# A change to a kernel

A Trainium2 kernel in raw Bass. Each change is traced through the code before it is run; then its result is given, and at the end why.

## The inputs

From the reference program:

~~~python
D_MODEL = 1024
BATCH = 1
SEQ = 512
DEPTH = 2
GRID_W = 64
CTX_LEN = 256
N_MIXERS = 3
RMS_EPS = 1e-6
CONV_WIDTH = 3
HGRN_HEADS = 8
HGRN_HEAD_DIM = D_MODEL // HGRN_HEADS
HGRN_CHUNK = 32
S5_GROUP = 16
S5_GROUPS = D_MODEL // S5_GROUP
S5_STATE = 64
S5_MIN_STEP = 1e-3
S5_MAX_STEP = 1e-1
S5_CLIP = 1e-4
PEER_HEADS = 8
PEER_NKEYS = 128
PEER_EXPERTS = PEER_NKEYS * PEER_NKEYS
PEER_QDIM = 256
PEER_HALF = PEER_QDIM // 2
PEER_TOPK = 16
PEER_BLOCK = 128
PEER_V_SCALE = 0.5
kernel_name = 'hybrid_conv_hgrn2_s5_peer_dit'
_drawn_inputs = setup_inputs
def setup_inputs(seed: int = 0) -> dict:
    key = jax.random.key(seed)
    ks = iter(jax.random.split(key, 40))
    nrm = lambda shape, scale: scale * jax.random.normal(next(ks), shape, jnp.float32)
    n_a, n_b, n_c = (_n_layers_of(kk) for kk in range(N_MIXERS))
    D = D_MODEL
    inv = D ** -0.5
    G, P, GC = S5_GROUPS, S5_STATE, S5_GROUP
    lam_im0 = math.pi * jnp.arange(P, dtype=jnp.float32)
    return {
        'x': nrm((BATCH, SEQ, D), 1.0),
        'c': nrm((BATCH, D), 1.0),
        'ctx': nrm((BATCH, CTX_LEN, D), 1.0),
        'c_ctx': nrm((D,), 1.0),
        'ada_w': nrm((DEPTH, D, 6 * D), 0.5 * inv),
        'ada_b': nrm((DEPTH, 6 * D), 0.02),
        'norm1_g': 1.0 + nrm((DEPTH, D), 0.02),
        'norm2_g': 1.0 + nrm((DEPTH, D), 0.02),
        'conv_w_in': nrm((n_a, D, 3 * D), inv),
        'conv_k': nrm((n_a, CONV_WIDTH, D), CONV_WIDTH ** -0.5),
        'conv_w_out': nrm((n_a, D, D), inv),
        'hgrn_w_in': nrm((n_b, D, 5 * D), inv),
        'hgrn_lb': nrm((DEPTH, 2, D), 0.1),
        'hgrn_norm_g': 1.0 + nrm((n_b, D), 0.02),
        'hgrn_w_out': nrm((n_b, D, D), inv),
        's5_lambda_re': -0.5 + nrm((n_c, 2, G, P), 0.01),
        's5_lambda_im': lam_im0 + nrm((n_c, 2, G, P), 0.01),
        's5_log_step': jax.random.uniform(next(ks), (n_c, 2, G), jnp.float32, math.log(S5_MIN_STEP), math.log(S5_MAX_STEP)),
        's5_b_re': nrm((n_c, G, P, GC), (2 * GC) ** -0.5),
        's5_b_im': nrm((n_c, G, P, GC), (2 * GC) ** -0.5),
        's5_c_re': nrm((n_c, 2, G, GC, P), (2 * P) ** -0.5),
        's5_c_im': nrm((n_c, 2, G, GC, P), (2 * P) ** -0.5),
        's5_d': nrm((n_c, D), 1.0),
        's5_w_glu': nrm((n_c, D, 2 * D), inv),
        'peer_w_q': nrm((DEPTH, D, PEER_HEADS * PEER_QDIM), inv),
        'peer_keys': nrm((DEPTH, PEER_HEADS, 2, PEER_NKEYS, PEER_HALF), PEER_HALF ** -0.5),
        'peer_u': nrm((DEPTH, PEER_EXPERTS, D), inv),
        'peer_v': nrm((DEPTH, PEER_EXPERTS, D), PEER_V_SCALE),
        'final_g': 1.0 + nrm((D,), 0.02),
    }
def setup_inputs(seed=0):
    import zlib
    import numpy as np
    out = dict(_drawn_inputs(seed))
    spreads = {}
    factors = {'ctx': 8.0,
     'c_ctx': 8.0,
     'norm1_g': 2.881,
     'norm2_g': 26.456,
     'hgrn_lb': 8.0,
     'hgrn_norm_g': 42.514,
     'final_g': 2.717}
    for name, (base, spread) in spreads.items():
        noise = np.random.default_rng([zlib.crc32(name.encode()), seed]).standard_normal(out[name].shape)
        drawn = base * np.exp(spread * noise) if base else spread * noise
        out[name] = __import__('jax').numpy.asarray(drawn.astype(out[name].dtype))
    for name, factor in factors.items():
        out[name] = (out[name] * factor).astype(out[name].dtype)
    return out
~~~

## The kernel

This version passes the check below. Parts that the changes do not touch are left out, as marked.

~~~python
from contextlib import ExitStack
import concourse.bass as bass
from concourse import mybir
from concourse.alu_op_type import AluOpType as ALU
ACT = mybir.ActivationFunctionType
AX = mybir.AxisListType
F32 = mybir.dt.float32
F32R = mybir.dt.float32r
U32 = mybir.dt.uint32
P = 128
D = 1024
KC = D // P
SEQ, CTX = 512, 256
TOK = SEQ + CTX
GRID_W = 64
HEADS = 8
# ... lines 17 to 19 left out
CHUNK = 32
XCH = SEQ // CHUNK
CCH = CTX // CHUNK
NCH = XCH + CCH
EPS = 1e-6
LOWEST = -3.0e38
RAW = 4
SPLIT = 2
# ... lines 28 to 34 left out
class Trunk:
    def __init__(self, nc, ctx, a):
        self.nc, self.a = nc, a
        def sb(name, shape, dt=F32):
            return ctx.enter_context(nc.sbuf_tensor(name, shape, dt))
        def sem(name):
            return ctx.enter_context(nc.semaphore(name))
# ... lines 42 to 44 left out
        self.h_hi = sb("h_hi", [P, KC, TOK], F32R)
        self.h_lo = sb("h_lo", [P, KC, TOK], F32R)
# ... lines 47 to 49 left out
        self.ident = sb("ident", [P, P])
# ... lines 51 to 55 left out
        self.gains = sb("gains", [P, 6, KC])
        self.lb = sb("lb", [P, 2, 2, KC])
        self.psum = ctx.enter_context(nc.psum_tensor("psum", [P, 8, 512], F32))
        self.raw_in = [sem(f"raw_in{i}") for i in range(RAW)]
        self.raw_at = [0] * RAW
        self.hi_done = sem("w_hi_done")
        self.lo_done = sem("w_lo_done")
        self.tile_done = sem("tile_product_done")
        self.acc_free = [sem(f"acc_free{x}") for x in range(2)]
        self.settled = sem("settled")
        self.tiles = 0
# ... lines 67 to 77 left out
    def settle(self, eng):
        eng.sem_inc(self.settled, 1)
# ... lines 80 to 82 left out
    def hi(self, act, i, slot, s, turn):
        act.wait_ge(self.raw_in[slot], turn * 16 + (self.raw_at[slot] + 16))
        act.wait_ge(self.tile_done, i + (self.tiles + 1))
        act.activation(self.w_hi[:, s, :], self.raw[:, slot, :], ACT.Copy).then_inc(self.hi_done, 1)
    def lo(self, pool, i, slot, s):
        pool.wait_ge(self.hi_done, i + (self.tiles + 1))
        pool.tensor_tensor(self.w_lo[:, s, :], self.raw[:, slot, :], self.w_hi[:, s, :].bitcast(F32),
                           ALU.subtract).then_inc(self.lo_done, 1)
    def product(self, pe, i, s, tokens, hi, lo, ks=range(KC)):
        if ks[0] == 0:
            pe.wait_ge(self.lo_done, i + (self.tiles + RAW + 1))
            pe.wait_ge(self.acc_free[s], i // 2 + (self.tiles // 2 + 1))
        for k in ks:
            wh = self.w_hi[:, s, k * P:(k + 1) * P]
            wl = self.w_lo[:, s, k * P:(k + 1) * P]
            for n, (t0, w) in enumerate(halves(tokens)):
                out = self.psum[:, 2 * s + n, 0:w]
                pe.matmul(out, wh, hi[:, k, t0:t0 + w], start=(k == 0), stop=False)
                pe.matmul(out, wh, lo[:, k, t0:t0 + w], start=False, stop=False)
                last = pe.matmul(out, wl, hi[:, k, t0:t0 + w], start=False, stop=(k == KC - 1))
        if ks[-1] == KC - 1:
            last.then_inc(self.tile_done, 1)
    def wait_product(self, eng, i):
        eng.wait_ge(self.tile_done, i + (self.tiles + SPLIT + 1))
    def acc(self, s, tokens):
        hv = halves(tokens)
        return self.psum[:, 2 * s:2 * s + len(hv), 0:hv[0][1]]
# ... lines 110 to 113 left out
def split_tokens(ap, tokens):
    return ap.rearrange("p (h w) -> p h w", h=len(halves(tokens)))
def stage_setup(t):
    nc, a = t.nc, t.a
    with ExitStack() as ctx:
        sb = lambda n, s, d=F32: ctx.enter_context(nc.sbuf_tensor(n, s, d))
# ... lines 120 to 134 left out
        with nc.Block() as block:
# ... lines 136 to 173 left out
            def _(pe):
# ... lines 175 to 181 left out
                with pe.Fori(0, 2 * N // 6) as q:
                    for i in range(6):
                        pe.wait_ge(aw_in[i % 3], q * 32 + 16 * (i // 3 + 1))
                        pe.wait_ge(row_out, q * 6 + (i + 1))
                        for k in range(KC):
                            last = pe.matmul(t.psum[0:2, i % 2, :], scond[:, k, :], aw[:, i % 3, k, :],
# ... lines 188 to 191 left out
                for layer in range(2):
                    for j in range(48):
                        last = pe.transpose(t.psum[:, 2 + layer, 2 * j:2 * j + 2],
# ... lines 195 to 231 left out
def stage_norm(t, layer, n, tokens):
# ... lines 233 to 237 left out
    with ExitStack() as ctx:
        sb = lambda nm, s, d=F32: ctx.enter_context(nc.sbuf_tensor(nm + tag, s, d))
# ... lines 240 to 246 left out
        xn_done, hf_done, hi_done, lo_done = (t.sem(s + tag) for s in ("xn_", "hf_", "hi_", "lo_"))
        stored = t.sem("stored" + tag) if final else None
        with nc.Block() as block:
            @block.scalar
            def _(act):
# ... lines 252 to 260 left out
                for k in range(KC):
# ... lines 262 to 264 left out
                    for t0, w, c in segs:
                        at = 24 * n + k
                        last = act.activation(hf[:, k % 2, t0:t0 + w], xn[:, k % 2, t0:t0 + w], ACT.Identity,
# ... lines 268 to 273 left out
            def _(pe):
                for k in range(KC):
                    pe.wait_ge(sq_done, k + 1)
                    for i, (t0, w) in enumerate(hv):
                        last = pe.matmul(t.psum[:, i, 0:w], t.ones[:], sq[:, k % 2, t0:t0 + w],
# ... lines 279 to 308 left out
def stage_conv(t, y_hi, y_lo):
    nc = t.nc
    T = TOK
    n = 3 * KC
    BODY = 12
    with ExitStack() as ctx:
        sb = lambda nm, s, d=F32: ctx.enter_context(nc.sbuf_tensor(nm, s, d))
# ... lines 316 to 322 left out
        y_done, yhi_done, ylo_done = t.sem("y_done"), t.sem("yhi_done"), t.sem("ylo_done")
        STEPS = 5
        with nc.Block() as block:
# ... lines 326 to 343 left out
            def _(act):
                def evac(q, i):
                    m = i // 3
                    c = q * (BODY // 3) + m
                    if i % 3 == 0:
                        t.wait_product(act, q * BODY + i)
                        act.wait_ge(z_done, c + 1)
                        act.activation(split_tokens(gc[:], T), t.acc(i % SPLIT, T), ACT.Copy).then_inc(gc_done, 1)
                        act.wait_ge(gc_done, c + 1)
                        act.sem_inc(t.acc_free[i % SPLIT], 1)
                    if i % 3 == 2:
                        act.wait_ge(y_done, c + 1)
                        act.activation(y_hi[:, bass.ds(c, 1), :].rearrange("p a n -> p (a n)"), y[:],
                                       ACT.Copy).then_inc(yhi_done, 1)
# ... lines 358 to 364 left out
            def _(dve):
# ... lines 366 to 368 left out
                with dve.Fori(0, n // BODY) as q:
                    for m in range(BODY // 3):
# ... lines 371 to 374 left out
                        dve.tensor_tensor(split_tokens(z[:], T), split_tokens(gc[:], T),
                                          t.acc((i + 1) % SPLIT, T), ALU.mult).then_inc(z_done, 1)
                        dve.wait_ge(z_done, c + 2)
                        dve.sem_inc(t.acc_free[(i + 1) % SPLIT], 1)
                        kk = kern[:, bass.ds(c, 1), :].rearrange("p a n -> p (a n)")
                        dve.tensor_scalar(zc[:], z[:], kk[:, 1:2], None, ALU.mult).then_inc(conv_step, 1)
                        s = 1
                        for tap in (0, 2):
                            dve.wait_ge(conv_step, c * STEPS + s)
                            for t0, rows, w in conv_rows():
                                zr = z[:, t0:t0 + rows * w].rearrange("p (r w) -> p r w", w=w)
                                cr = zc[:, t0:t0 + rows * w].rearrange("p (r w) -> p r w", w=w)
                                src = zr[:, :, 0:w - 1] if tap == 0 else zr[:, :, 1:w]
                                dst = cr[:, :, 1:w] if tap == 0 else cr[:, :, 0:w - 1]
                                dve.scalar_tensor_tensor(out=dst, in0=src, scalar=kk[:, tap:tap + 1], in1=dst,
                                                         op0=ALU.mult, op1=ALU.add).then_inc(conv_step, 1)
# ... lines 391 to 394 left out
                        dve.tensor_tensor(split_tokens(y[:], T), split_tokens(zc[:], T),
                                          t.acc((i + 2) % SPLIT, T), ALU.mult).then_inc(y_done, 1)
                        dve.wait_ge(y_done, c + 1)
                        dve.sem_inc(t.acc_free[(i + 2) % SPLIT], 1)
# ... lines 399 to 404 left out
def stage_mix_out(t, layer, w_name, tokens, y_hi, y_lo):
    nc = t.nc
    segs = [(0, SEQ, 0)] + ([(SEQ, CTX, 1)] if tokens == TOK else [])
    with ExitStack() as ctx:
        tmp = ctx.enter_context(nc.sbuf_tensor(f"mix{layer}", [P, 2, tokens], F32))
        copied, added = t.sem(f"mix_copied{layer}"), t.sem(f"mix_added{layer}")
        with nc.Block() as block:
# ... lines 412 to 424 left out
            def _(act):
                def evac(i):
                    t.wait_product(act, i)
                    if i >= 2:
                        act.wait_ge(added, len(segs) * (i - 1))
                    act.activation(split_tokens(tmp[:, i % 2], tokens), t.acc(i % SPLIT, tokens),
                                   ACT.Copy).then_inc(copied, 1)
                    act.wait_ge(copied, i + 1)
                    act.sem_inc(t.acc_free[i % SPLIT], 1)
# ... lines 434 to 449 left out
def stage_rank(t, layer, tokens, top, top_i):
    nc = t.nc
    blocks = tokens // P
    n, BODY = LISTS, 4
    tag = f"r{layer}"
    with ExitStack() as ctx:
        sb = lambda nm, s, d=F32: ctx.enter_context(nc.sbuf_tensor(nm + tag, s, d))
# ... lines 457 to 465 left out
        with nc.Block() as block:
# ... lines 467 to 479 left out
            def _(pe):
                pe.wait_ge(k_in, 16)
                def scores(c, i):
                    pe.wait_ge(q_done, c + 1)
                    pe.wait_ge(s_done, c + 1)
                    for b in range(blocks):
                        last = pe.matmul(score_bank(b), qT[:, i % 2, b * P:(b + 1) * P],
                                         keys[:, bass.ds(c, 1), :].rearrange("p a n -> p (a n)"),
                                         start=True, stop=True)
                    last.then_inc(s_mm, 1)
# ... lines 490 to 499 left out
            def _(act):
                act.sem_inc(s_done, 1)
                act.sem_inc(taken, 2)
                def query(c, i):
                    t.wait_product(act, c)
                    act.wait_ge(s_mm, c + 1)
                    act.activation(split_tokens(qT[:, i % 2], tokens), t.acc(i % SPLIT, tokens),
                                   ACT.Copy).then_inc(q_done, 1)
                    act.wait_ge(q_done, c + 1)
                    act.sem_inc(t.acc_free[i % SPLIT], 1)
                def score(c, i):
                    act.wait_ge(s_mm, c + 3)
                    act.wait_ge(taken, c + 1)
                    for h in range(0, blocks, 4):
                        m = min(4, blocks - h)
                        last = act.activation(sc[:, i % 2, h:h + m], t.psum[:, 4 + h // 4, 0:m * P].rearrange(
                            "p (b k) -> p b k", k=P), ACT.Copy)
                        last.then_inc(s_cp, 1)
# ... lines 518 to 534 left out
            def _(dve):
                with dve.Fori(0, n // BODY) as q:
                    for i in range(BODY):
# ... lines 538 to 560 left out
                        dst = lambda x: x[:, :, bass.ds(c, 1), :].rearrange("p b a k -> p b (a k)")
                        dve.tensor_copy(dst(top), t8[:, s].rearrange("p b a k -> p b (a k)")).then_inc(taken_v, 1)
                        dve.tensor_copy(dst(top_i), i8[:, s].rearrange("p b a k -> p b (a k)")).then_inc(taken_v, 1)
# ... lines 564 to 566 left out
def stage_gates(t, layer, tokens, top, top_i, g_dram, act_dram):
# ... lines 568 to 573 left out
    with ExitStack() as ctx:
        sb = lambda nm, s, d=F32: ctx.enter_context(nc.sbuf_tensor(nm + tag, s, d))
# ... lines 576 to 596 left out
        with nc.Block() as block:
            @block.vector
            def _(dve):
# ... lines 600 to 602 left out
                with dve.Fori(0, blocks) as b:
# ... lines 604 to 612 left out
                    for part in range(2):
                        o = 8 * part
                        t.settle(dve)
                        for h in range(HEADS):
                            last = dve.max(best[:, h, o:o + 8], flat(h))
                        step(last)
                        t.settle(dve)
                        for h in range(HEADS):
                            last = dve.max_index(pos[:, h, o:o + 8], best[:, h, o:o + 8], flat(h))
                        step(last)
                        if part == 0:
                            t.settle(dve)
                            for h in range(HEADS):
                                last = dve.match_replace(flat(h), best[:, h, 0:8], flat(h), LOWEST)
# ... lines 627 to 651 left out
                    for q in range(P // 8):
                        for u in range(2):
                            dve.wait_ge(g_mm, b * (P // 4) + q * 2 + (u + 1))
                            for r in range(4 * u, 4 * u + 4):
                                col = lambda c: selT[:, c, q * 8 + r:q * 8 + r + 1]
                                dve.tensor_scalar(oi[:, r], t.iota[:], col(0), None, ALU.is_equal)
                                last = dve.tensor_scalar(oj[:, r], t.iota[:], col(1), col(2), ALU.is_equal, ALU.mult)
                            last.then_inc(oh_ready, 1)
                assert n[0] == DV, n
            @block.tensor
            def _(pe):
                pe.sem_inc(g_cp, 2)
                up = lambda c, i, ks=range(KC): t.product(pe, c, i % SPLIT, tokens, t.h_hi, t.h_lo, ks)
                with pe.Fori(0, blocks) as b:
# ... lines 666 to 669 left out
                    for c in range(3):
                        last = pe.transpose(t.psum[:, 6, c * P:(c + 1) * P], sel[:, c], t.ident[:])
                    last.then_inc(sel_T, 1)
                    for i in range(PRE, AHEAD):
                        for k in range(KC):
# ... lines 675 to 677 left out
                            for r in range(4):
                                last = pe.matmul(t.psum[:, 4 + u, r * P:(r + 1) * P], oi[:, 4 * u + r],
                                                 oj[:, 4 * u + r], start=True, stop=True)
                            last.then_inc(g_mm, 1)
                            up(b * AHEAD + i, i, [k])
            @block.scalar
            def _(act):
                for x in range(2):
                    act.sem_inc(stored[x], 16)
                def ahead(b, i):
# ... lines 688 to 693 left out
                    act.sem_inc(t.acc_free[i % SPLIT], 1)
# ... lines 695 to 699 left out
                with act.Fori(0, blocks) as b:
# ... lines 701 to 705 left out
                    for s in range(STAGES):
                        act.wait_ge(stored[s % 2], b * (16 * STAGES // 2) + 16 * (s // 2 + 1))
                        with act.Fori(0, STEPS_S) as q:
                            for u in range(2):
                                act.wait_ge(g_mm, b * (P // 4) + q * 2 + (s * (STAGE_T // 4) + u + 3))
                                act.activation(stage[:, s % 2, :, bass.ds(q * 8 + 4 * u, 4)],
                                               t.psum[:, 4 + u, :].rearrange("p (t j) -> p j t", j=NKEYS),
                                               ACT.Copy).then_inc(g_cp, 1)
# ... lines 714 to 746 left out
def stage_experts(t, layer, tokens, g_dram, act_dram):
    nc = t.nc
    T = tokens
# ... lines 750 to 753 left out
    R = AHEAD * tokens // P
    QR = R // QUAD
    with ExitStack() as ctx:
        sb = lambda nm, s, d=F32: ctx.enter_context(nc.sbuf_tensor(nm + tag, s, d))
# ... lines 758 to 768 left out
        v_in = [t.sem(f"v_in{x}{tag}") for x in range(2)]
        vhi_done, vlo_done, out_mm, out_free, pair_done = (
            t.sem(x + tag) for x in ("vhi_done", "vlo_done", "out_mm", "out_free", "pair_done"))
        with nc.Block() as block:
            @block.sync
            def _(sp):
# ... lines 775 to 778 left out
                def quad(q, stored, more):
# ... lines 780 to 783 left out
                    for i in range(QUAD):
# ... lines 785 to 792 left out
                        sp.dma_start(vr[:, i % 2, :], t.a[f"peer_v{layer}"][bass.ds(c, 1)].rearrange(
                            "a p n -> p (a n)")).then_inc(v_in[i % 2], 16)
# ... lines 795 to 818 left out
            def _(pe):
                def pair(p, odd):
                    pe.wait_ge(alo_done, p * 2 + 2)
                    pe.wait_ge(vlo_done, p * 2 + 4)
                    for m in range(NT):
                        d, (t0, w, _) = m // len(segs), segs[m % len(segs)]
                        pe.wait_ge(out_free, p * NT + (m + 1))
                        for j in range(2):
                            sl = 2 * odd + j
# ... lines 828 to 831 left out
                            last = pe.matmul(out, vl, a_hi[:, sl, t0:t0 + w], start=False, stop=(j == 1))
                        last.then_inc(out_mm, 1)
# ... lines 834 to 852 left out
            def _(act):
                def chunk(c, i, stored, turn):
                    if not stored:
# ... lines 856 to 860 left out
                        act.sem_inc(t.acc_free[i % SPLIT], 1)
                    if turn is not None:
                        t.hi(act, c + SPLIT, (i + SPLIT) % RAW, i % SPLIT, turn)
                    act.wait_ge(v_in[i % 2], vturn(c, i))
                    act.wait_ge(pair_done, turn_q * 2 + (i // 2 + 1))
                    act.activation(v_hi[:, i, :], vr[:, i % 2, :], ACT.Copy).then_inc(vhi_done, 1)
                    act.wait_ge(gated, c + 6)
                    act.activation(a_hi[:, i, :], act_f[:, i % 2], ACT.Copy).then_inc(ahi_done, 1)
# ... lines 869 to 883 left out
            def _(dve):
                def chunk(q, i, stored):
# ... lines 886 to 894 left out
                    dve.tensor_tensor(a, a, g, ALU.mult).then_inc(gated, 1)
# ... lines 896 to 899 left out
                def gather(p, part=None):
                    for m in range(NT) if part is None else range(part * NT // 2, (part + 1) * NT // 2):
# ... lines 902 to 904 left out
                        dve.scalar_tensor_tensor(out=x, in0=t.psum[:, 4 + m % 4, 0:w],
                                                 scalar=t.mod[:, layer, cond, 40 + d:41 + d], in1=x,
                                                 op0=ALU.mult, op1=ALU.add).then_inc(out_free, 1)
# ... lines 908 to 919 left out
                with dve.Fori(QR, n // QUAD) as q:
# ... lines 921 to 925 left out
        t.end_stage(n, RAW)
def stage_hgrn(t, y):
    nc = t.nc
    n, PER, BODY, N_RAW = 5 * HEADS, 5, 10, 2
    LAYER = 1
    MID = (CHUNK // 2, CHUNK - 1 - CHUNK // 2)
    LAST = (CHUNK - 1, 0)
    ORDER = ([XCH + c for c in range(CCH)] + list(range(XCH)),
             [XCH + CCH - 1 - c for c in range(CCH)] + [XCH - 1 - c for c in range(XCH)])
    KV = [(s, d) for s in range(NCH - 1) for d in range(2)]
    ROWS = P // CHUNK
    KVG = [KV[i:i + 2 * ROWS] for i in range(0, len(KV), 2 * ROWS)]
    BLOCK = [[ORDER[d][ROWS * x] // ROWS for x in range(NCH // ROWS)] for d in range(2)]
    BLK = TOK // P
    with ExitStack() as ctx:
        sb = lambda nm, s, d=F32: ctx.enter_context(nc.sbuf_tensor(nm, s, d))
        f = [sb(f"f{d}", [P, TOK]) for d in range(2)]
        kk = [sb(f"kk{d}", [P, TOK]) for d in range(2)]
        b = [sb(f"b{d}", [P, TOK]) for d in range(2)]
        e = [sb(f"e{d}", [P, TOK]) for d in range(2)]
        qm = [sb(f"qm{d}", [P, SEQ]) for d in range(2)]
        km = [sb(f"km{d}", [P, SEQ]) for d in range(2)]
# ... lines 948 to 954 stand in the diff
        probs = [sb(f"probs{d}", [P, SEQ]) for d in range(2)]
        same = [sb(f"same{d}", [P, P]) for d in range(2)]
        state = [t.raw[:, N_RAW:RAW].rearrange("p a (c x) -> p (a c) x", x=P), sb("state1", [P, XCH, P])]
        names = ("reset_done", "mask_done", "f_in", "v_in", "q_in", "z_in", "f_done", "k_done", "ln_done", "b_done",
                 "d1", "d1_exp", "m_done", "d2", "d2_exp", "kd_done", "b_exp", "qd_done", "dc_done",
# ... lines 960 to 965 stand in the diff
        osq = e[1][:, 0:SEQ]
        orn = b[0][:, 0:SEQ]
        ony = b[1][:, 0:SEQ]
        with nc.Block() as block:
            @block.sync
            def _(sp):
                with sp.Fori(0, n // BODY) as q:
                    for i in range(BODY):
                        t.load(sp, t.a["hgrn_w_in"][bass.ds(q * BODY + i, 1)].rearrange("a p n -> p (a n)"),
                               q * BODY + i, i % N_RAW, N_RAW, None)
            @block.gpsimd
            def _(pool):
                pool.memset(reset[:], 1.0).then_inc(S["reset_done"], 1)
                for d in range(2):
                    pool.memset(same[d][:], 1.0).then_inc(S["mask_done"], 1)
                    pool.memset(probs[d][:], 0.0).then_inc(S["reset_done"], 1)
                pool.wait_ge(S["reset_done"], 3)
                pool.memset(av(reset)[:, :, 0:1], 0.0).then_inc(S["reset_done"], 1)
                m = 2
                for d in range(2):
                    sv = same[d][:].rearrange("p (c l) -> p c l", l=CHUNK)
                    sign = 1 if d == 0 else -1
                    pool.wait_ge(S["mask_done"], m)
                    pool.affine_select(out=sv, in_=sv, compare_op=ALU.is_ge, fill=0.0, base=0,
                                       pattern=[[sign * CHUNK, P // CHUNK], [sign, CHUNK]],
                                       channel_multiplier=-sign).then_inc(S["mask_done"], 1)
                    m += 1
                    pool.wait_ge(S["mask_done"], m)
                    pool.affine_select(out=sv, in_=sv, compare_op=ALU.is_ge, fill=0.0,
                                       base=0 if d == 0 else CHUNK - 1,
                                       pattern=[[-sign * CHUNK, P // CHUNK], [0, CHUNK]],
# ... lines 997 to 1045 stand in the diff
                            last = pe.matmul(bank(2 * d + x % 2), kd_tok[d][:, g],
# ... lines 1047 to 1052 stand in the diff
                            sl = slice(g * P, (g + 1) * P)
                            pe.matmul(bank(3)[:, sl], v_tok[:, g], probs[d][:, sl],
                                      start=(d == 0 and g == 0), stop=False, skip_group_check=True)
                    pe.wait_ge(S["qd_done"], h * 2 + 2)
                    for d in range(2):
                        for c in range(XCH):
                            sl = slice(c * CHUNK, (c + 1) * CHUNK)
# ... lines 1060 to 1131 stand in the diff
                        dve.tensor_scalar(f[d][:], f[d][:], hs(t.lb[:, 1, d]), hs(t.lb[:, 0, d]), ALU.mult,
                                          ALU.add).then_inc(S["f_done"], 1)
                        dve.wait_ge(S["f_done"], h * 2 + d + 1)
                        dve.tensor_scalar(kk[d][:], f[d][:], -1.0, 1.0, ALU.mult, ALU.add).then_inc(S["k_done"], 1)
                    for d in range(2):
                        dve.wait_ge(S["ln_done"], h * 2 + d + 1)
                        w = slice(None) if d == 0 else slice(None, None, -1)
                        dve.tensor_tensor_scan(b[d][:, w], reset[:], f[d][:, w], 0.0, ALU.mult,
                                               ALU.add).then_inc(S["b_done"], 1)
                    dve.wait_ge(S["q_in"], h + 1)
                    for d in range(2):
                        dve.wait_ge(S["b_done"], h * 2 + d + 1)
                        dve.tensor_tensor(av(e[d]), bcl(av(b[d])[:, :, LAST[d]:LAST[d] + 1], NCH), av(b[d]),
                                          ALU.subtract).then_inc(S["d2"], 1)
                        dve.tensor_tensor(xv(qm[d]), xv(b[d]), bcl(xv(b[d])[:, :, MID[d]:MID[d] + 1], XCH),
                                          ALU.subtract).then_inc(S["d1"], 1)
                        dve.wait_ge(S["d1_exp"], h * 4 + 2 * d + 2)
                        dve.tensor_tensor(km[d][:], km[d][:], kk[d][:, 0:SEQ], ALU.mult).then_inc(S["m_done"], 1)
                        dve.tensor_tensor(qm[d][:], qm[d][:], qs[:], ALU.mult).then_inc(S["m_done"], 1)
                        dve.wait_ge(S["d2_exp"], h * 2 + d + 1)
                        dve.wait_ge(S["m_done"], h * 4 + 2 * d + 1)
                        dve.tensor_tensor(kk[d][:], kk[d][:], e[d][:], ALU.mult).then_inc(S["kd_done"], 1)
                        dve.wait_ge(S["b_exp"], h * 2 + d + 1)
                        dve.tensor_tensor(qd[d][:], qd[d][:], qs[:], ALU.mult).then_inc(S["qd_done"], 1)
                    dve.wait_ge(S["mask_done"], 6)
                    for d in range(2):
                        dve.wait_ge(S["score_mm"], h * 2 + d + 1)
                        t.settle(dve)
                        dve.copy_predicated(probs[d][:].rearrange("p (g l) -> p g l", l=P),
                                            same[d][:].bitcast(U32).unsqueeze(1).to_broadcast([P, SEQ // P, P]),
                                            t.psum[:, 6].rearrange("p (g l) -> p g l", l=P)).then_inc(S["prob_done"], 1)
                    dve.wait_ge(S["dc_done"], h * 2 + 2)
                    at = 0
                    for x, grp in enumerate(KVG):
                        dve.wait_ge(S["kv_mm"], h * len(KVG) + x + 1)
                        for s, d in grp:
                            c = ORDER[d][s]
                            r = c % ROWS
                            kv = t.psum[:, 4 + 2 * d + x % 2, r * P:(r + 1) * P]
                            dst = state[d][:, ORDER[d][max(s + 1, CCH)]]
                            if s == 0:
                                ins = dve.tensor_copy(dst, kv)
                            else:
                                dve.wait_ge(S["st_done"], h * len(KV) + at - 1)
                                ins = dve.scalar_tensor_tensor(
                                    out=dst, in0=state[d][:, ORDER[d][max(s, CCH)]], scalar=dc[d][:, c:c + 1],
                                    in1=kv, op0=ALU.mult, op1=ALU.add)
                            ins.then_inc(S["st_done"], 1)
                            at += 1
                        dve.wait_ge(S["st_done"], h * len(KV) + at)
                        dve.sem_inc(S["kv_free"], 1)
                    dve.wait_ge(S["oroot"], h + 1)
                    dve.reciprocal(orn, orn).then_inc(S["on"], 1)
                    dve.wait_ge(S["on"], h * 2 + 1)
                    dve.tensor_tensor(ony, o, orn, ALU.mult).then_inc(S["on"], 1)
# ... lines 1187 to 1199 stand in the diff
    hi_done, lo_done = t.sem("y_hi_done"), t.sem("y_lo_done")
    with nc.Block() as block:
        @block.scalar
        def _(act):
            for k in range(KC):
                act.activation(t.h_hi[:, k, 0:SEQ], y[:, k], ACT.Copy).then_inc(hi_done, 1)
        @block.vector
        def _(dve):
            for k in range(KC):
                dve.wait_ge(hi_done, k + 1)
                dve.tensor_tensor(t.h_lo[:, k, 0:SEQ], y[:, k], t.h_hi[:, k, 0:SEQ].bitcast(F32),
                                  ALU.subtract).then_inc(lo_done, 1)
            dve.wait_ge(lo_done, KC)
def hybrid_trunk(nc, a):
    with ExitStack() as ctx:
        t = Trunk(nc, ctx, a)
        g_dram = [nc.dram_tensor(f"gates{i}", [GROUPS, P, T // STAGE_T, QUAD * STAGE_T], F32, kind="Internal").ap()
                  for i, T in enumerate((TOK, SEQ))]
        act_dram = [nc.dram_tensor(f"acts{i}", [AHEAD * T // P, P, T], F32, kind="Internal").ap()
                    for i, T in enumerate((TOK, SEQ))]
        stage_setup(t)
        t.retire()
        for layer, tokens in enumerate((TOK, SEQ)):
            stage_norm(t, layer, 0, TOK)
            t.retire()
            with ExitStack() as mix:
                if layer == 0:
                    y_hi = mix.enter_context(nc.sbuf_tensor("y_hi", [P, KC, TOK], F32R))
                    y_lo = mix.enter_context(nc.sbuf_tensor("y_lo", [P, KC, TOK], F32R))
# ... lines 1229 to 1253 left out
def kernel(**inputs):
# ... lines 1255 to 1261 left out
    def tiles(w):
# ... lines 1263 to 1297 left out
~~~

## The check

Each version is built for the chip and then run in the instruction-level simulator with its race detector on. The run must end, and the outputs must be finite and agree with the reference within bounds. A version can fail by a data race, a semaphore race, a deadlock, NaN or inf, wrong values, a read of memory that it has not written, or a refusal by the build. The simulator fills memory that was never written with NaN and refuses most reads of bytes that still belong to an earlier tile.

## Change 1, to the kernel above

~~~diff
--- before.py
+++ after.py
@@ -948,7 +948,7 @@
         qd = [sb(f"qd{d}", [P, SEQ]) for d in range(2)]
         dc = [sb(f"dc{d}", [P, NCH]) for d in range(2)]
         reset = sb("reset", [P, TOK])
-        vT, qs, zs = sb("vT", [P, TOK]), sb("qs", [P, SEQ]), sb("zs", [P, SEQ])
+        vT, qs, zs = sb("vT", [P, TOK]), sb("qs", [P, SEQ]), sb("zs", [P, 2, SEQ])
         v_tok = sb("v_tok", [P, BLK, P])
         v_by_chunk = sb("v_by_chunk", [P, BLK, ROWS, P])
         kd_tok = [sb(f"kd_tok{d}", [P, BLK, P]) for d in range(2)]
@@ -960,6 +960,12 @@
                  "tok_mm", "tok_cp", "score_mm", "prob_done", "kv_mm", "st_done", "kv_free", "o_mm", "o_cp",
                  "osq", "osum", "oroot", "orstd", "on", "y_done", "vc_part", "vc_done")
         S = {x: t.sem("h_" + x) for x in names}
+        def turns(eng, turn):
+            with eng.Fori(0, HEADS // 2 - 1) as q:
+                for u in range(2):
+                    turn(q, u, 1)
+            turn(HEADS // 2 - 1, 0, 2)
+            turn(HEADS // 2 - 1, 1, 0)
         xv = lambda ap: ap[:, 0:SEQ].rearrange("p (c l) -> p c l", l=CHUNK)
         av = lambda ap: ap[:].rearrange("p (c l) -> p c l", l=CHUNK)
         o = e[0][:, 0:SEQ]
@@ -997,49 +1003,60 @@
                                        channel_multiplier=sign).then_inc(S["mask_done"], 1)
                     m += 1
                 pool.memset(v_by_chunk[:], 0.0).then_inc(S["vc_part"], 1)
-                with pool.Fori(0, HEADS // 2) as q:
-                    for u in range(2):
-                        h = q * 2 + u
-                        for i in range(PER * u, PER * (u + 1)):
-                            t.lo(pool, q * BODY + i, i % N_RAW, i % SPLIT)
-                        pool.wait_ge(S["vc_part"], h * ROWS + 1)
-                        pool.wait_ge(S["tok_cp"], h * 3 + 2)
-                        t.settle(pool)
-                        for r in range(ROWS):
-                            rows = slice(r * CHUNK, (r + 1) * CHUNK)
-                            pool.tensor_copy(v_by_chunk[rows, :, r], v_tok[rows]).then_inc(S["vc_part"], 1)
-                        pool.wait_ge(S["vc_part"], h * ROWS + (ROWS + 1))
-                        pool.sem_inc(S["vc_done"], 1)
+                def lo(q, j):
+                    t.lo(pool, q * BODY + j, j % N_RAW, j % SPLIT)
+                def turn(q, u, more):
+                    h = q * 2 + u
+                    j0 = PER * (u + 1) + SPLIT
+                    if more:
+                        lo(q, j0)
+                    pool.wait_ge(S["vc_part"], h * ROWS + 1)
+                    pool.wait_ge(S["tok_cp"], h * 3 + 2)
+                    last = q * BODY + j0 if more else n - 1
+                    pool.wait_ge(t.lo_done, last + (t.tiles + RAW + 1))
+                    t.settle(pool)
+                    for r in range(ROWS):
+                        rows = slice(r * CHUNK, (r + 1) * CHUNK)
+                        pool.tensor_copy(v_by_chunk[rows, :, r], v_tok[rows]).then_inc(S["vc_part"], 1)
+                    pool.wait_ge(S["vc_part"], h * ROWS + (ROWS + 1))
+                    pool.sem_inc(S["vc_done"], 1)
+                    if more:
+                        for i in range(1, PER if more == 1 else PER - SPLIT):
+                            lo(q, j0 + i)
+                for j in range(PER + SPLIT):
+                    lo(0, j)
+                turns(pool, turn)
             @block.tensor
             def _(pe):
                 def bank(x):
                     return t.psum[:, 4 + x]
-                def head(h, i0):
-                    for i in range(PER):
-                        t.product(pe, h * PER + i, (i0 + i) % SPLIT, TOK if i < 3 else SEQ, t.h_hi, t.h_lo)
-                    srcs = (vT, kk[0], kk[1])
-                    for x, src in enumerate(srcs):
-                        if x == 0:
-                            pe.wait_ge(S["v_in"], h + 1)
-                        else:
-                            pe.wait_ge(S["kd_done"], h * 2 + x)
-                        pe.wait_ge(S["tok_cp"], h * 3 + (x + 1))
-                        for g in range(BLK):
-                            last = pe.transpose(bank(g // 4)[:, (g % 4) * P:(g % 4 + 1) * P],
-                                                src[:, g * P:(g + 1) * P], t.ident[:])
-                        last.then_inc(S["tok_mm"], 1)
-                    for d in range(2):
-                        pe.wait_ge(S["m_done"], h * 4 + 2 * d + 2)
-                        pe.wait_ge(S["prob_done"], h * 2 + d + 1)
-                        for g in range(SEQ // P):
-                            sl = slice(g * P, (g + 1) * P)
-                            last = pe.matmul(bank(2)[:, sl], km[d][:, sl], qm[d][:, sl], start=True, stop=True)
-                        last.then_inc(S["score_mm"], 1)
+                def tile(q, u, i):
+                    j = PER * u + i
+                    t.product(pe, q * BODY + j, j % SPLIT, TOK if i < 3 else SEQ, t.h_hi, t.h_lo)
+                def to_tokens(h, x):
+                    src = (vT, kk[0], kk[1])[x]
+                    if x == 0:
+                        pe.wait_ge(S["v_in"], h + 1)
+                    else:
+                        pe.wait_ge(S["kd_done"], h * 2 + x)
+                    pe.wait_ge(S["tok_cp"], h * 3 + (x + 1))
+                    for g in range(BLK):
+                        last = pe.transpose(bank(g // 4)[:, (g % 4) * P:(g % 4 + 1) * P],
+                                            src[:, g * P:(g + 1) * P], t.ident[:])
+                    last.then_inc(S["tok_mm"], 1)
+                def scores(h, d):
+                    pe.wait_ge(S["m_done"], h * 4 + 2 * d + 2)
+                    pe.wait_ge(S["prob_done"], h * 2 + d + 1)
+                    for g in range(SEQ // P):
+                        sl = slice(g * P, (g + 1) * P)
+                        last = pe.matmul(bank(2)[:, sl], km[d][:, sl], qm[d][:, sl], start=True, stop=True)
+                    last.then_inc(S["score_mm"], 1)
+                def key_values(h):
                     pe.wait_ge(S["tok_cp"], h * 3 + 4)
                     pe.wait_ge(S["vc_done"], h + 1)
                     pe.wait_ge(S["prob_done"], h * 2 + 3)
                     pe.wait_ge(S["o_cp"], h + 1)
-                    for x, grp in enumerate(KVG):
+                    for x in range(len(KVG)):
                         pe.wait_ge(S["kv_free"], h * len(KVG) + (x + 1))
                         for d in range(2):
                             g = BLOCK[d][x]
@@ -1047,6 +1064,7 @@
                                              v_by_chunk[:, g].rearrange("p r x -> p (r x)"),
                                              start=True, stop=True)
                         last.then_inc(S["kv_mm"], 1)
+                def output(h):
                     pe.wait_ge(S["st_done"], h * len(KV) + len(KV))
                     for d in range(2):
                         for g in range(SEQ // P):
@@ -1060,72 +1078,94 @@
                             last = pe.matmul(bank(3)[:, sl], state[d][:, c], qd[d][:, sl], start=False,
                                              stop=(d == 1 and c == XCH - 1), skip_group_check=True)
                     last.then_inc(S["o_mm"], 1)
+                def turn(q, u, more):
+                    h = q * 2 + u
+                    nxt = lambda i: tile(q, u + 1, i) if more else None
+                    nxt(0)
+                    to_tokens(h, 0)
+                    nxt(1)
+                    for d in range(2):
+                        to_tokens(h, d + 1)
+                        scores(h, d)
+                    nxt(2)
+                    key_values(h)
+                    nxt(3)
+                    output(h)
+                    nxt(4)
                     pe.wait_ge(S["osq"], h + 1)
                     pe.matmul(bank(2), t.ones[:], osq, start=True, stop=True).then_inc(S["osum"], 1)
                 for x in ("tok_cp", "prob_done", "o_cp"):
                     pe.sem_inc(S[x], 1)
                 pe.sem_inc(S["kv_free"], 2)
-                with pe.Fori(0, HEADS // 2) as q:
-                    for u in range(2):
-                        head(q * 2 + u, PER * u)
+                for i in range(PER):
+                    tile(0, 0, i)
+                turns(pe, turn)
             @block.scalar
             def _(act):
-                def head(q, u):
+                def hi(q, j):
+                    t.hi(act, q * BODY + j, j % N_RAW, j % SPLIT, q * (BODY // N_RAW) + j // N_RAW)
+                def evac(q, u, i, more=1):
+                    j = PER * u + i
                     h = q * 2 + u
-                    for i in range(PER):
-                        j = PER * u + i
-                        t.hi(act, q * BODY + j, j % N_RAW, j % SPLIT, q * (BODY // N_RAW) + j // N_RAW)
-                        if i == 0:
-                            act.wait_ge(S["y_done"], h + 1)
-                        else:
-                            evac(q, u, i - 1)
-                    evac(q, u, PER - 1)
+                    t.wait_product(act, q * BODY + j)
+                    T = TOK if i < 3 else SEQ
+                    dst = (f[0][:], f[1][:], vT[:], qs[:], zs[:, u % 2])[i]
+                    func = (ACT.Sigmoid, ACT.Sigmoid, ACT.Copy, ACT.Silu, ACT.Silu)[i]
+                    name = ("f_in", "f_in", "v_in", "q_in", "z_in")[i]
+                    act.activation(split_tokens(dst, T), t.acc(j % SPLIT, T), func).then_inc(S[name], 1)
+                    act.wait_ge(S[name], h * 2 + (i + 1) if i < 2 else h + 1)
+                    act.sem_inc(t.acc_free[j % SPLIT], 1)
+                    if more == 1 or i < PER - SPLIT:
+                        hi(q, j + SPLIT)
+                def copy_tokens(h, x):
+                    dst = (v_tok, kd_tok[0], kd_tok[1])[x]
+                    act.wait_ge(S["tok_mm"], h * 3 + (x + 1))
+                    for g0, g1 in ((0, 4), (4, BLK)):
+                        last = act.activation(dst[:, g0:g1], t.psum[:, 4 + g0 // 4, 0:(g1 - g0) * P].rearrange(
+                            "p (g x) -> p g x", x=P), ACT.Copy)
+                    last.then_inc(S["tok_cp"], 1)
+                def turn(q, u, more):
+                    h = q * 2 + u
+                    nxt = lambda i: evac(q, u + 1, i, more) if more else None
                     for d in range(2):
-                        act.wait_ge(S["k_done"], h * 2 + d + 1)
+                        act.wait_ge(S["k_done"], h * 2 + (d + 1))
                         act.activation(f[d][:], f[d][:], ACT.Ln).then_inc(S["ln_done"], 1)
+                    act.wait_ge(S["b_done"], h * 2 + 2)
+                    nxt(0)
                     for d in range(2):
-                        act.wait_ge(S["b_done"], h * 2 + d + 1)
                         act.activation(qd[d][:], b[d][:, 0:SEQ], ACT.Exp).then_inc(S["b_exp"], 1)
                         act.activation(dc[d][:].unsqueeze(2), av(b[d])[:, :, LAST[d]:LAST[d] + 1],
                                        ACT.Exp).then_inc(S["dc_done"], 1)
-                        act.wait_ge(S["d2"], h * 2 + d + 1)
+                        act.wait_ge(S["d2"], h * 2 + (d + 1))
                         act.activation(e[d][:], e[d][:], ACT.Exp).then_inc(S["d2_exp"], 1)
-                        act.wait_ge(S["d1"], h * 2 + d + 1)
+                        act.wait_ge(S["d1"], h * 2 + (d + 1))
                         act.activation(km[d][:], qm[d][:], ACT.Exp, scale=-1.0).then_inc(S["d1_exp"], 1)
-                        act.wait_ge(S["d1_exp"], h * 4 + 2 * d + 1)
+                        act.wait_ge(S["d1_exp"], h * 4 + (2 * d + 1))
                         act.activation(qm[d][:], qm[d][:], ACT.Exp).then_inc(S["d1_exp"], 1)
-                    dsts = (v_tok, kd_tok[0], kd_tok[1])
-                    for x, dst in enumerate(dsts):
-                        act.wait_ge(S["tok_mm"], h * 3 + x + 1)
-                        for g0, g1 in ((0, 4), (4, BLK)):
-                            last = act.activation(dst[:, g0:g1], t.psum[:, 4 + g0 // 4, 0:(g1 - g0) * P].rearrange(
-                                "p (g x) -> p g x", x=P), ACT.Copy)
-                        last.then_inc(S["tok_cp"], 1)
+                    copy_tokens(h, 0)
+                    nxt(1)
+                    copy_tokens(h, 1)
+                    copy_tokens(h, 2)
+                    nxt(2)
+                    act.wait_ge(S["qd_done"], h * 2 + 2)
+                    nxt(3)
                     act.wait_ge(S["o_mm"], h + 1)
                     act.activation(o, t.psum[:, 7], ACT.Copy).then_inc(S["o_cp"], 1)
                     act.wait_ge(S["o_cp"], h + 2)
                     act.activation(osq, o, ACT.Square).then_inc(S["osq"], 1)
+                    nxt(4)
                     act.wait_ge(S["osum"], h + 1)
                     act.activation(orn, t.psum[:, 6], ACT.Sqrt, bias=t.eps[:], scale=1.0 / P).then_inc(S["oroot"], 1)
-                def evac(q, u, i):
-                    j = PER * u + i
-                    h = q * 2 + u
-                    t.wait_product(act, q * BODY + j)
-                    T = TOK if i < 3 else SEQ
-                    dst = (f[0], f[1], vT, qs, zs)[i][:, 0:T]
-                    func = (ACT.Sigmoid, ACT.Sigmoid, ACT.Copy, ACT.Silu, ACT.Silu)[i]
-                    name = ("f_in", "f_in", "v_in", "q_in", "z_in")[i]
-                    act.activation(split_tokens(dst, T), t.acc(j % SPLIT, T), func).then_inc(S[name], 1)
-                    act.wait_ge(S[name], h * 2 + i + 1 if i < 2 else h + 1)
-                    act.sem_inc(t.acc_free[j % SPLIT], 1)
-                act.sem_inc(S["y_done"], 1)
-                with act.Fori(0, HEADS // 2) as q:
-                    for u in range(2):
-                        head(q, u)
+                for j in range(SPLIT):
+                    hi(0, j)
+                for i in range(PER):
+                    evac(0, 0, i)
+                turns(act, turn)
             @block.vector
             def _(dve):
                 bcl = lambda ap, c: ap.to_broadcast([P, c, CHUNK])
-                def head(h):
+                def turn(q, u, more):
+                    h = q * 2 + u
                     hs = lambda ap: ap[:, bass.ds(h, 1)]
                     for d in range(2):
                         dve.wait_ge(S["f_in"], h * 2 + d + 1)
@@ -1187,13 +1227,11 @@
                     dve.wait_ge(S["on"], h * 2 + 2)
                     dve.wait_ge(S["z_in"], h + 1)
                     dve.scalar_tensor_tensor(out=y[:, bass.ds(h, 1)].rearrange("p a n -> p (a n)"), in0=ony,
-                                             scalar=hs(t.gains[:, 5]), in1=zs[:], op0=ALU.mult,
+                                             scalar=hs(t.gains[:, 5]), in1=zs[:, u], op0=ALU.mult,
                                              op1=ALU.mult).then_inc(S["y_done"], 1)
-                    dve.wait_ge(S["y_done"], h + 2)
+                    dve.wait_ge(S["y_done"], h + 1)
                 dve.wait_ge(S["reset_done"], 4)
-                with dve.Fori(0, HEADS // 2) as q:
-                    for u in range(2):
-                        head(q * 2 + u)
+                turns(dve, turn)
         t.end_stage(n, N_RAW)
 def stage_split(t, y):
     nc = t.nc
~~~

### Trace

1. The diff in order.
   - `zs` grows from [P, SEQ] to [P, 2, SEQ], adding 2048 bytes per partition.
   - `turns` is new: a loop of 3 trips with u = 0, 1 and more = 1, then turn(3, 0, 2) and turn(3, 1, 0).
   - Pool: `lo` runs ahead, 0..6 first and then five per turn from j0. There is a new wait on `lo_done` before `settle`.
   - PE: `head` is split into pieces, and the next head's five tiles are interleaved (banks 0-3 beside 4-7).
   - ACT: `evac` of the next head is interleaved, `hi` runs two tiles ahead, and the `y_done` wait and seed are removed.
   - DVE: `zs[:, u]` is read, and the final wait becomes `y_done` h + 1.

2. Trip and tile counts. Heads: q = 0..2 with u = 0, 1 give 0..5, then 6 and 7.
   - PE: the prologue does tiles 0..4. Turn (q, u) does q*10 + 5(u+1) + i: 5..9 at (0,0), 10..14 at (0,1), 30..34 at (2,1), 35..39 at (3,0), none at (3,1). Total 40.
   - ACT: `hi` 0, 1, then each `evac` issues j + 2: 2..6, 7..11, 12..16 and so on. Turn (2,1) ends at 36. Turn (3,0) has more = 2, so i < 3 gives 37, 38, 39. Total 40.
   - Pool: 0..6, then 7..11 (j0 = 7), then 12..16. Turn (2,1) ends at 36; turn (3,0) does 37 and range(1, 3) gives 38, 39. Total 40.

3. Slot arithmetic. `t.hi` gets turn q*5 + j//2 and slot j % 2. For q = 0, j = 16 that is occurrence 8 of slot 0, and for q = 2, j = 16 occurrence 18 of tile 36. Both equal (q*10+j)//2. Accumulator j % 2 agrees with the parity of q*10 + j, so `acc_free[s]` at i//2 still refers to tile i-2. This closes.

4. Can the pool's new wait be unreachable? `last + (t.tiles + RAW + 1)` is the same threshold that `product` uses for tile `last`. Turn (0,0) waits for tile 7, just issued; turn (3,1) waits for n - 1 = 39, issued in (3,0). Only pool work already ahead in its queue is awaited, so it completes.

5. Is there a cycle between engines? Trace turn h.
   - PE's tile 0 of h+1 needs `lo` from the pool's previous turn and `hi` from ACT's previous nxt(3). Both precede.
   - ACT waits `b_done` h*2+2, which DVE reaches using only Ln outputs. It evacuates tile 0 and issues `hi` for tile 2, which the pool's first `lo` needs before its `tok_cp` wait.
   - PE does `to_tokens(h,0)`, ACT copies; only then does ACT do nxt(1), matching PE's order. PE's next `tok_cp` wait h*3+2 is met before nxt(1).
   - `to_tokens(h,1)` and scores(0) need `kd_done` and `m_done`, whose ACT exponentials were issued before the copy. Scores(1) needs DVE's first copy_predicated, which needs score_mm.
   - `key_values` needs `vc_done`; the pool needs only the v copy and tile 2's `lo`. Tile 3 then needs the pool's `lo` after `vc_done`, with `hi` from ACT nxt(1).
   - Tile 4 stands before PE's `osq` wait; ACT issues Square before evacuating tile 4. Its `hi` came in nxt(2). No cycle is found.

6. Removed ACT wait: `y_done` formerly ordered every evacuation after the whole previous head. Each destination needs a replacement.
   - f[0], f[1]: the last reader is the scan. `act.wait_ge(S["b_done"], h * 2 + 2)` stands before nxt(0).
   - vT: read by transpose x = 0. nxt(2) follows copy_tokens(h, 2), hence tok_mm h*3+3.
   - qs: read by the products into qm and qd. `qd_done` h*2+2 covers qd. Does anything cover qm? PE's scores(1) waits `m_done` h*4+4 and precedes tile 3, whose tile_done `evac` awaits. Closed by that chain.
   - zs: turn h writes half (u+1)%2, last read by head h-1's y. ACT has waited o_mm h+1, PE had waited st_done of head h, and DVE entered head h only after `y_done` h. Ordered.

7. The seed of `y_done`. The ACT `sem_inc` is gone, so the value after head h is h+1, and the wait is now `h + 1`. Consistent; only DVE increments it.

8. Other buffers ACT reaches sooner. qd and dc for h+1 follow ACT's o_mm wait of h, which follows PE's reads and, through st_done, DVE's dc reads. v_tok for h+1 also follows o_mm; `key_values` waited `vc_done`, so the pool's reads are done. v_by_chunk for h+1 is written after `tok_cp` (h+1)*3+2, again after o_mm of h, so PE's kv reads are over. km is rewritten after `d1` of h+1, which DVE issues after score_mm of h.

9. PSUM banks. The moved tiles use 0-3 only.
   - Banks 4, 5: transposes for h+1 come after output(h) waited all of st_done, so DVE has read the kv values.
   - Bank 6: the norm sum is read by ACT's Sqrt. Scores(h+1, 0) wait `m_done` from DVE's turn h+1, after DVE awaited `oroot` of h. Closed.
   - Bank 7: kv of h waits `o_cp` h+1, the copy of head h-1.
   The Trainium skill's PSUM page makes two engines on one bank and quadrant an error; no such pair is left unordered here.

10. e and b aliases: o, osq, orn, ony. Square into e[1] follows o_mm, hence st_done and DVE's use of e. PE reads osq before osum, and DVE rewrites e[1] in the next head only after `oroot`. Ordered.

11. Operands. `zs[:, u % 2]` is a [P, 512] slice, split as before; `zs[:, u]` as `in1` has 512 columns like `ony`. The full slices of f, vT and qs have T columns. Tail turns pass Python integers, which suit `bass.ds` and the waits. Half u of `zs` is written by evac(…, 4) before DVE's `z_in` h+1.

12. Space. The stage's buffers:
   - f, kk, b, e 24576; qm, km, qd, probs 16384; same 1024; state1 8192; reset and vT 6144.
   - qs 2048; zs 4096; v_tok 3072; v_by_chunk 12288; kd_tok 6144; dc 192. Sum 84160.
   - h_hi and h_lo 49152. By inferred shapes: raw and w tiles 32768, y 16384, a residual 24576, small tensors near 2700.
   That gives about 209700 bytes of the about 208 KiB usable that the skill's SBUF page implies. Some allocations are left out, so the exact total cannot be formed; the estimate fits with about 3 KiB.

13. Weighing. No unordered access, cycle or bad count was found. The riskiest new access is the early write of qs in nxt(3), closed by `qd_done` plus tile 3 following scores(1) on PE; next is the f overwrite, closed by the `b_done` wait. The remaining doubt is unseen space and omitted lines. The forecast is that the version passes.

Verdict before the run: it passes the check (chance of passing: 83 in 100).

### Result

The version passed the check.

## Why change 1 passed

A near version failed with a data race:

~~~text
RaceCondition: Serialization hazard (Pool instruction with Q7 core 2 reading SBUF partitions 32-47 then Pool instruction with Q7 core 0 reading SBUF partitions 32-47): the earlier instruction is Pool instruction #333 and engine Pool is only synchronized with Pool instructions through #331 when the current instruction issues; two Q7 cores both reading, or both writing, the same 16 SBUF partitions at the same time can corrupt data and hang the Pool engine (seen on trn2 hardware). Make the Pool engine wait for the earlier instruction's completion before it issues the current one.
Earlier instruction:
[cut]
~~~

From that version to this one:

~~~diff
--- before.py
+++ after.py
@@ -1013,4 +1013,6 @@
                     pool.wait_ge(S["vc_part"], h * ROWS + 1)
                     pool.wait_ge(S["tok_cp"], h * 3 + 2)
+                    last = q * BODY + j0 if more else n - 1
+                    pool.wait_ge(t.lo_done, last + (t.tiles + RAW + 1))
                     t.settle(pool)
                     for r in range(ROWS):
~~~

The near version differs only in the pool's `turn`. `lo(q, j0)` runs a `tensor_tensor` starting at partition 0, so Q7 core 2 serves partitions 32-47. The copy `pool.tensor_copy(v_by_chunk[rows, :, r], v_tok[rows])` with r = 1 starts at partition 32, so core 0 serves 32-47.

The rule comes from the message: two cores both reading, or both writing, the same 16 partitions need a completion wait between the instructions. The Trainium skill's GPSIMD page agrees that consecutive Pool instructions do not hold the cores to each other.

Formerly `pool.wait_ge(S["tok_cp"], h * 3 + 2)` sufficed: PE transposed vT only after all five tiles of the head, and each `product` waited on `lo_done`. Now the `lo` ahead is tile 2 of the next head, which `tok_cp` does not follow. `t.settle(pool)` waits for nothing.

The line that keeps it right is `pool.wait_ge(t.lo_done, last + (t.tiles + RAW + 1))`. Without it, the near version failed with core 2 then core 0 reading partitions 32-47; that `lo` and the r = 1 copy fit those cores, and the added wait on that `lo` removed the fault. In the other direction, `pool.wait_ge(S["vc_part"], h * ROWS + (ROWS + 1))` precedes the next `lo`.

On a chip. No chip run of this version is shown, and a pass in the simulator leaves that open.

The trace in hindsight. The forecast was right. Steps 5 to 10 decided it, tracing engine order and buffer reuse, and the run supports them. Recounted: tiles 0 to 39 on each engine, `last` = 7 at the first turn, 37 at (3,0) and 39 at (3,1), stage buffers 84160 bytes.

The gap is step 4: it tested the new `lo_done` wait only for reachability, not for what it protects, and no step compared the copies' start partitions with those of `lo`. Step 13 named qs as riskiest, while the near run failed on the Pool pair.

Step 12 rested partly on left-out allocations and inferred shapes; the pass settles that the space fits.

To carry over. When a software pipeline moves a Pool instruction over all partitions ahead of Pool copies that start at another partition, check for a wait on that instruction's own completion; an older wait may have covered it only through the former order.
